# A change to a kernel

A Trainium2 kernel in raw Bass. Each change is traced through the code before it is run; then its result is given, and at the end why.

## The inputs

From the reference program:

~~~python
D_MODEL = 1024
BATCH = 1
SEQ = 256
DEPTH = 2
GRID_W = 64
CTX_LEN = 256
HEAD_DIM = 64
ROPE_BASE = 10000.0
EPS = 1e-6
NEG_INF = -1e30
ATTN_SCALE = HEAD_DIM ** -0.5
Q_BLOCK = 128
CHUNK = 128
A_GROUPS = 4
A_GROUP_DIM = 128
A_WIDTH = A_GROUPS * A_GROUP_DIM
B_HEADS = 4
B_QK_WIDTH = 2 * B_HEADS * HEAD_DIM
B_V_DIM = 2 * HEAD_DIM
B_V_WIDTH = B_HEADS * B_V_DIM
KV_START = 2 * A_WIDTH + B_QK_WIDTH
EVEN_IN = 2 * A_WIDTH + 2 * B_QK_WIDTH + B_V_WIDTH
EVEN_OUT = A_WIDTH + B_V_WIDTH
C_HEADS = 16
C_KV_HEADS = 4
C_GROUP = C_HEADS // C_KV_HEADS
WINDOW = 128
C_Q_WIDTH = C_HEADS * HEAD_DIM
C_KV_WIDTH = C_KV_HEADS * HEAD_DIM
C_IN = C_Q_WIDTH + 2 * C_KV_WIDTH
FFN_HIDDEN = ((8 * D_MODEL + 3 * 256 - 1) // (3 * 256)) * 256
N_EVEN = (DEPTH + 1) // 2
N_ODD = DEPTH // 2
CHUNK_2 = 64
SWA_HEADS = 8
SWA_KV_HEADS = 2
SWA_GROUP = SWA_HEADS // SWA_KV_HEADS
SWA_WINDOW = 128
SWA_WIN_CHUNKS = (SWA_WINDOW + CHUNK_2 - 1) // CHUNK_2
RWKV_HEADS = 4
RWKV_W_RANK = 64
def setup_inputs(seed=0):
    out = dict(first_inputs(seed))
    for name, value in second_inputs(seed + 1).items():
        if name != "x":
            out[name + "_2"] = value
    return out
def setup_inputs(seed=0):
    import zlib
    import numpy as np
    out = dict(_drawn_inputs(seed))
    spreads = {}
    factors = {'norm1_g': 4.962,
     'norm2_g': 4.889,
     'sgu_b': 2.839,
     'diff_lq1': 8.0,
     'diff_lk1': 2.965,
     'diff_lq2': 2.913,
     'diff_subln_g': 6.918,
     'odd_sink': 8.0,
     'swa_sinks_2': 8.0,
     'rwkv_w_up_2': 4.546,
     'rwkv_a0_2': 8.0,
     'rwkv_k_k_2': 6.424,
     'rwkv_k_a_2': 4.824,
     'rwkv_gn_g_2': 5.117,
     'rwkv_gn_b_2': 8.0,
     'gate_bias_2': 4.828,
     'router_b_2': 5.618}
    for name, (base, spread) in spreads.items():
        noise = np.random.default_rng([zlib.crc32(name.encode()), seed]).standard_normal(out[name].shape)
        drawn = base * np.exp(spread * noise) if base else spread * noise
        out[name] = __import__('jax').numpy.asarray(drawn.astype(out[name].dtype))
    for name, factor in factors.items():
        out[name] = (out[name] * factor).astype(out[name].dtype)
    return out
~~~

## The kernel

This version passes the check below. Parts that the changes do not touch are left out, as marked.

~~~python
from contextlib import ExitStack
from itertools import product
import numpy as np
import concourse.bass as bass
from concourse import mybir
F32 = mybir.dt.float32
F32R = mybir.dt.float32r
U32 = mybir.dt.uint32
ALU = mybir.AluOpType
ACT = mybir.ActivationFunctionType
AX_X = mybir.AxisListType.X
P = 128
D = 1024
KD = D // P
T = 256
# ... lines 16 to 33 left out
CHUNK = 4
RING = 11
SPLIT = 6
AHEAD = 4
# ... lines 38 to 41 left out
BR_K = (4, 2, 2, 2)
UNITS_FFN = 2 * FH + KD
ALPHA = 4.0 ** 0.25
SCR = 23040
NARROW = 32
C_SWA, C_RWKV, C_FOX, C_DSA, C_GATE = 0, 768, 1792, 2564, 3272
# ... lines 48 to 52 left out
for _l in range(2):
# ... lines 54 to 62 left out
    at, out = 0, {}
# ... lines 64 to 67 left out
PO, NPAR = offsets(PARAM_COLS)
CO, NCON = offsets(CONST_COLS)
# ... lines 70 to 105 left out
    low = (r // 2 == c64 // 2) & (r > c64)
    high = (r // 2 == c64 // 2) & (r < c64)
# ... lines 108 to 118 left out
ADA_BATCHES = ((0, 4), (4, 8), (8, 12), (12, 16), (16, 20), (20, 24))
# ... lines 120 to 122 left out
PAIRS = [(i, j) for i in (0, 2, 3, 1) for j in range(KD)]
# ... lines 124 to 131 left out
def mixer_fill():
    order = []
    def gate(n):
        order.append(("gate", n))
    def branch(n):
# ... lines 137 to 156 left out
    branch(KD)
    assert sum(n for kind, n in order if kind == "gate") == len(PAIRS) * KD
    assert sum(n for kind, n in order if kind == "branch") == len(PAIRS)
# ... lines 160 to 165 stand in the diff
    def tiles(name, idx, cols, k=KD, row=0, width=P):
        for c in cols:
            for kk in range(k):
                blocks.append((name, idx, row + kk * P, c, width))
    def group(cols):
        assert len(cols) == GROUP
        for kk in range(KD):
# ... lines 173 to 178 left out
        for kk in range(KD):
# ... lines 180 to 182 left out
        for kk in range(KD):
# ... lines 184 to 218 left out
    for l in range(2):
# ... lines 220 to 224 left out
        for kk in range(KD):
            blocks.append((w, (l,), kk * P, (C_DSA + 256, C_DSA + 640), 64))
        tiles(w, (l,), [C_FOX + 768], width=4)
        tiles(w, (l,), [C_SWA + 640])
# ... lines 229 to 245 stand in the diff
        if l == 0:
# ... lines 247 to 249 left out
        else:
            for e in range(EXPERTS):
                starts.append(len(blocks) // CHUNK)
                for q in range(UNITS):
                    for kk in range(KD):
                        for name in ("exp_w1_2", "exp_w3_2"):
                            for f in range(2 * q, min(2 * q + 2, FH)):
                                blocks.append((name, (0, e), kk * P, f * P, P))
                for half in range(2):
                    for f in range(FH):
# ... lines 260 to 266 stand in the diff
            return ctx.enter_context(nc.sbuf_tensor(name, [P, *shape], dt))
        def sem(name):
            return ctx.enter_context(nc.semaphore(name))
        with ExitStack() as streaming:
            ring = streaming.enter_context(nc.sbuf_tensor("ring", [P, RING, CHUNK * P], F32))
            WH = streaming.enter_context(nc.sbuf_tensor("WH", [P, SPLIT, CHUNK * P], F32R))
            WL = streaming.enter_context(nc.sbuf_tensor("WL", [P, SPLIT, CHUNK * P], F32R))
        with ExitStack() as weighing:
            weighing.enter_context(nc.sbuf_tensor("under_slots", [P, (RING + 2 * SPLIT) * CHUNK * P], F32))
            YEH = weighing.enter_context(nc.sbuf_tensor("YEH", [P, 2, D], F32R))
            YEL = weighing.enter_context(nc.sbuf_tensor("YEL", [P, 2, D], F32R))
        with ExitStack() as late:
            late.enter_context(nc.sbuf_tensor("under_late", [P, (RING + 2 * SPLIT) * CHUNK * P + KD * TT + NPAR + CO["rot"][0]], F32))
# ... lines 280 to 282 left out
        with ExitStack() as rounding:
            rounding.enter_context(nc.sbuf_tensor("under_rounded", [P, (RING + 2 * SPLIT) * CHUNK * P], F32))
            XR = rounding.enter_context(nc.sbuf_tensor("XR", [P, KD, TT], F32R))
        slots = sb("slots", RING + 2 * SPLIT, CHUNK * P)
        X = sb("X", KD, TT)
# ... lines 288 to 293 left out
        with ExitStack() as feed_forward:
            def ffb(name, *shape, dt=F32):
                return feed_forward.enter_context(nc.sbuf_tensor(name, [P, *shape], dt))
            AH, AL = ffb("AH", KD, TT, dt=F32R), ffb("AL", KD, TT, dt=F32R)
            HH, HL = ffb("HH", FH, TT, dt=F32R), ffb("HL", FH, TT, dt=F32R)
            SQ, RS = ffb("SQ", KD, TT), ffb("RS", TT)
            TMP = ffb("TMP", 2, TT)
        with ExitStack() as projecting:
            PH = projecting.enter_context(nc.sbuf_tensor("PH", [P, KD, TT], F32R))
            projecting.enter_context(nc.sbuf_tensor("gap0", [P, 4096], F32))
            CL = projecting.enter_context(nc.sbuf_tensor("CL", [P, KD, TT], F32R))
            CH1 = projecting.enter_context(nc.sbuf_tensor("CH1", [P, KD, T], F32R))
            PL = projecting.enter_context(nc.sbuf_tensor("PL", [P, KD, TT], F32R))
        with ExitStack() as routing:
            def rtb(name, *shape, dt=F32):
                return routing.enter_context(nc.sbuf_tensor(name, [P, *shape], dt))
# ... lines 310 to 323 left out
        with ExitStack() as ending:
            ending.enter_context(nc.sbuf_tensor("under_tokens", [P, 2 * KD * TT], F32))
# ... lines 326 to 328 left out
        AHN, ALN, HHN, HLN = narrow(AH), narrow(AL), narrow(HH), narrow(HL)
        PHN, PLN, CLN = narrow(PH), narrow(PL), narrow(CL)
        EARLY_HI, EARLY_LO = (buffer[:, :, NARROW:NARROW + T + 2] for buffer in (AH, AL))
# ... lines 332 to 337 stand in the diff
        ROWS_EVEN, ROWS_ODD = bank[6], bank[7]
# ... lines 339 to 343 left out
        def pr(name, a=0, b=None):
            lo, hi = PO[name]
            return par[:, lo + a:(hi if b is None else lo + b)]
        def cn(name, a=0, b=None):
            lo, hi = CO[name]
# ... lines 349 to 399 left out
        CAT2 = A[:, :, :].rearrange("p a b -> p (a b)")[:, 0:2560].rearrange("p (a b) -> p a b", a=10)
# ... lines 401 to 454 left out
        w_loaded = [sem(f"w_loaded{i}") for i in range(RING)]
        w_taken, w_read = sem("w_taken"), sem("w_read")
# ... lines 457 to 461 left out
        a_lo = sem("a_lo")
        gemm_done, gemm_free = sem("gemm_done"), sem("gemm_free")
        w_hi, split_begun = sem("w_hi"), sem("split_begun")
# ... lines 465 to 470 left out
        n_sq, n_mm, n_root, n_x, n_a = sem("norm_sq"), sem("norm_mm"), sem("norm_root"), sem("norm_x"), sem("norm_a")
        n_mean, n_c, n_sum = sem("norm_mean"), sem("norm_centred"), sem("norm_sum")
        n_first = sem("norm_first_sum")
        n_out = sem("norm_written")
# ... lines 475 to 478 left out
        at_s, at_m, at_e, at_n = sem("att_scores"), sem("att_max"), sem("att_exp"), sem("att_normed")
# ... lines 480 to 482 left out
        ready = sem("ready")
# ... lines 484 to 505 left out
        def unit(q, k, nk, mask, sink, vals, dst, last=True, bias=None, half=None):
# ... lines 507 to 563 left out
            return slice(n * HD, (n + 1) * HD)
        def head_cols(m):
# ... lines 566 to 571 stand in the diff
                if whole(n):
                    sp.wait_ge(w_read, read_count(n) + 1)
                else:
                    sp.wait_ge(w_taken, split_index(n) + 1)
            first_par, first_con = slice(0, FIRST_PAR), slice(0, FIRST_CON)
            sp.dma_start(par[:, first_par], params[:, first_par]).then_inc(cond_in, 16)
            for s in range(RING):
                sp.dma_start(ring[:, s, :], stream[s]).then_inc(w_loaded[s], 16)
                if s == 0:
                    sp.dma_start(con[:, first_con], consts[:, first_con]).then_inc(first_in, 16)
                if s == 7:
                    sp.dma_start(X[:, :, :], xin).then_inc(x_in, 16)
# ... lines 584 to 599 left out
            for p in range(TILE_PAIRS * EXPERTS):
# ... lines 601 to 621 left out
                sp.dma_start(pair(p), experts[bass.ds(which[ROUNDS[k][0]] * TILE_PAIRS + r, 1)]).then_inc(pair_loaded[p % PAIR_SLOTS], 16)
# ... lines 623 to 626 left out
                    sp.dma_start(out[t, :, cols], ZO[:, t, cols]).then_inc(out_done, 16)
# ... lines 628 to 634 stand in the diff
                    pe.wait_ge(w_loaded[slot], 16 * (n // CHUNK // RING + 1))
                    st["free"] += 1
                return ring[:, slot, c * P:(c + 1) * P]
            def read_signal(ins):
                if st["free"]:
                    ins.then_inc(w_read, st["free"])
                    st["free"] = 0
            def mm(o, l, r, start, stop, end=False):
                ins = pe.matmul(o, l, r, start=start, stop=stop)
                if end:
                    ins.then_inc(gemm_done, 1)
                else:
                    read_signal(ins)
# ... lines 648 to 653 stand in the diff
                return bank[u % BANKS]
            def tile(rhs, k, tt, m=P):
                b = unit_begin()
                for kk in range(k):
                    w = weight(st["n"])
                    mm(b[0:m, 0:tt], w[:, 0:m], rhs(kk), kk == 0, kk == k - 1, kk == k - 1)
                    st["n"] += 1
            def split_tile(o, hi, lo, k, fresh=False, hidden=False):
                for kk in range(k):
                    if fresh:
                        pe.wait_ge(a_lo, st["alo"] + kk + 1)
# ... lines 665 to 671 left out
                    wh, wl = (W[:, s % SPLIT, c][:, 0:o.shape[0]] for W in (WH, WL))
# ... lines 673 to 680 left out
            def split_group(tts, hi, lo, fresh=True):
                units = [unit_begin()[:, 0:tt] for tt in tts]
                for kk in range(KD):
# ... lines 684 to 687 left out
                    for t, (o, tt) in enumerate(zip(units, tts)):
                        wh, wl = (W[:, s % SPLIT, t * P:(t + 1) * P] for W in (WH, WL))
# ... lines 690 to 720 left out
            def early_tile(ni, o, width, last):
                for kk in range(KD):
# ... lines 723 to 727 left out
                    wh, wl = (W[:, s % SPLIT, c] for W in (WH, WL))
                    hi, lo = EARLY_HI[:, kk, 0:width], early_lo_of(ni)[:, kk, 0:width]
# ... lines 730 to 739 left out
            def norm_step(ni, kk):
# ... lines 741 to 753 left out
                if kk == back_at:
                    for t in range(T // P):
                        pe.wait_ge(n_spread, spread_before(ni) + t + 1)
# ... lines 757 to 767 stand in the diff
            def out_projection(high, low, tt, ni):
                split_group((tt,) * GROUP, lambda kk, n: high[:, kk, 0:n], lambda kk, n: low[:, kk, 0:n])
                st["alo"] += KD
                for j in range(GROUP, KD):
# ... lines 772 to 778 stand in the diff
                    first = at == 0
                    if first:
                        pe.wait_ge(w_taken, s + 1)
                    wh, wl = (W[:, s % SPLIT, at:at + n * P] for W in (WH, WL))
                    for t, o in enumerate(units):
                        tok = slice(t * P, (t + 1) * P)
                        ins = pe.matmul(o, hi[:, kk, tok], wh, start=kk == 0, stop=False)
                        if first and t == 0:
                            ins.then_inc(split_begun, 1)
# ... lines 788 to 793 left out
            def skip_to_chunk():
                st["n"] += -st["n"] % CHUNK
            def whole_end():
                st["free"] += 1
            def ada_quad(rows, g, h):
                lo, hi = next(b for b in ADA_BATCHES if b[0] <= g < b[1])
# ... lines 800 to 812 left out
            def ada_turn(row):
                b = st["ada"]
                lo, hi = ADA_BATCHES[b]
# ... lines 816 to 866 left out
            def attention(us, kind, early, late=None):
                pairs, per = len(us) // 2, 2 if kind == "odd" else 1
# ... lines 869 to 885 left out
                            ins.then_inc(at_s, 1)
# ... lines 887 to 892 stand in the diff
                            if p >= 2:
# ... lines 894 to 931 left out
            def ready_wait():
                st["ready"] += 1
                pe.wait_ge(ready, st["ready"])
            def gates(n):
                for _ in range(n):
                    g, kk = divmod(st["gate"], KD)
# ... lines 938 to 953 stand in the diff
                ins = pe.matmul(o, hi, WHE[:, s, at:at + w], start=start, stop=False)
# ... lines 955 to 958 left out
            def dispatch():
                pe.wait_ge(gemm_free, st["u"])
                pe.wait_ge(route_tables, 2)
# ... lines 962 to 968 stand in the diff
                    for c in range(4):
                        ins = pe.transpose(bank[2 + 2 * t + dh][:, c * P:(c + 1) * P], X[:, 4 * dh + c, t * P:(t + 1) * P], ident)
# ... lines 971 to 987 left out
            def gather(g, n):
                first, count = GATHERS[g]
                b, blocks = gathered_bank(g, n), 4 // count
# ... lines 991 to 1269 left out
            whole_end()
# ... lines 1271 to 1276 stand in the diff
                projection(T, m=4, apart=True)
                split_tok_tiles(2, 1, apart=True)
                split_tok_tiles(2, 1, apart=True)
# ... lines 1280 to 1419 left out
                gates(TAIL_GATES[1])
                ready_wait()
                dup_unit(cn("blk64"), YS[:, :, :].rearrange("p a b -> p (a b)"), 512)
# ... lines 1423 to 1430 stand in the diff
                else:
                    skip_to_chunk()
                    experts()
        @block.scalar
        def _(act):
            st = dict(u=0, a=0, t=0, g=0, tmp=0, c=0, h=0, ada=0, p=0, pair=0, early=0)
            def f(o, i, fn, **kw):
                return nc.scalar.activation(o, i, fn, **kw)
            def copy_rows(rows, row):
                act.wait_ge(ada_row, st["ada"] + 1)
                f(row[:, :], rows[:, :], ACT.Copy).then_inc(ada_copied, 1)
# ... lines 1442 to 1456 left out
            def early_norm(ni, high, bias, eps, begin, limits):
                after = limits[-1]
                f(small(160, 1), pr("eps6"), ACT.Sqrt)
                for j in range(KD):
                    high_to(limits[min(j + 1, KD - 1)])
                    act.wait_ge(gemm_free, begin + j + 1)
                    if j == 0 and early_shift(ni) is not None:
                        f(EARLY_HI[:, :, SHIFT_COL], early_shift(ni), ACT.Copy)
                        f(EARLY_HI[:, :, GAIN_COL], early_gain(ni), ACT.Copy)
                    if ni < 5:
                        f(SQ[:, j, 0:T], X[:, j, 0:T], ACT.Square).then_inc(n_sq, 1)
                    f(EARLY_HI[:, j, 0:T], X[:, j, 0:T], ACT.Copy, scale=early_gain(ni)[:, j:j + 1]).then_inc(early_hi, 1)
                high_to(after + 2)
                if ni < 5:
                    norm_root(ni, T, eps)
                else:
                    high_to(after + 3)
                    for j in range(KD):
                        act.wait_ge(n_c, KD * (ni - 5) + j + 1)
                        f(SQ[:, j, 0:T], X[:, j, 0:T], ACT.Square).then_inc(n_sq, 1)
                    high_to(after + 6)
                    norm_root(ni, T, eps)
# ... lines 1479 to 1497 stand in the diff
                    f(token_root[:, 0:tt // P], NORM[:, 0:tt // P], ACT.Sqrt, bias=eps).then_inc(n_root, 1)
                    return
                f(RS[:, 0:tt], (NORM if ni else FIRST_NORM)[:, 0:tt], ACT.Sqrt, bias=eps).then_inc(n_root, 1)
            def norm_written(ni, tt, high, bias):
                if high is not None:
                    for j in range(KD):
                        act.wait_ge(n_x, KD * ni + j + 1)
# ... lines 1505 to 1513 left out
            def x_written(ni, bias):
                for j in range(KD):
                    act.wait_ge(n_x, KD * ni + j + 1)
                    f(X[:, j, 0:T], SQ[:, j, 0:T], ACT.Identity, bias=bias(j, 0)).then_inc(n_out, 1)
            def attention(us, kind, gates_at=None):
                pairs, per = len(us) // 2, 2 if kind == "odd" else 1
# ... lines 1520 to 1584 left out
            def diff_sqrt(n):
                h, cols = diff_part(n)
                act.wait_ge(diff_mean, n + 1)
                f(SQM[:, 4 + h, cols], DIFF(n), ACT.Sqrt, bias=pr("eps6")).then_inc(diff_root, 1)
            def diff_high(n):
                h, cols = diff_part(n)
                act.wait_ge(diff_normed, n + 1)
                f(PH[:, 4 + h, cols], CAT0[:, 4 + h, cols], ACT.Copy).then_inc(a_hi, 1)
            def gates(l, n):
                for p in range(st["p"], st["p"] + n):
                    i, j = PAIRS[p]
                    g = l * len(PAIRS) + p
                    act.wait_ge(gate_mm, g + 1)
                    if slot_before(p) is not None and slot_before(p) >= 0:
# ... lines 1599 to 1607 stand in the diff
                        act.wait_ge(split_begun, s - SPLIT + 2)
                    f(WH[:, s % SPLIT, :], ring[:, c % RING, :], ACT.Copy).then_inc(w_hi, 1)
                    st["c"] += 1
# ... lines 1611 to 1750 left out
            tail = ffn(0, 2, TT)
# ... lines 1752 to 1758 left out
            for j in range(KD):
                act.wait_ge(at_out, 16 + 2 * (j + 1))
                f(CH1[:, j, :], CAT1[:, j, :], ACT.Copy).then_inc(a_hi, 1)
# ... lines 1762 to 1770 stand in the diff
                act.wait_ge(fox_e, l + 1)
                f(FC[0:4, 3, :], FC[0:4, 3, :], ACT.Ln, bias=1.0).then_inc(fox_ln, 1)
# ... lines 1773 to 1796 left out
                for j in range(KD):
                    act.wait_ge(gate_used, l * len(PAIRS) + len(PAIRS) - KD + j + 1)
                    f(PLN[:, j, 0:T], ACC[:, j, :], ACT.Copy, scale=0.5).then_inc(a_hi, 1)
# ... lines 1800 to 1807 left out
                if l == 0:
                    st["u"] = UB[l]["ffn"]
                    tail = ffn(4, 2, T, between, early=True)
# ... lines 1811 to 1826 stand in the diff
            def free(ins):
# ... lines 1828 to 1844 left out
            def norm(ni, tt, gain, shift, high, low, gains_of=None, between=None):
# ... lines 1846 to 1850 left out
                if 0 < ni < 5:
# ... lines 1852 to 1855 left out
                    root = NORM
                else:
                    link(V.reciprocal(RS[:, 0:tt], RS[:, 0:tt]))
                    root = RS
# ... lines 1860 to 1863 left out
                dst = X if shift is None else SQ
                lows = 0
                for j in range(KD + 1):
# ... lines 1867 to 1876 left out
                    upto = j + 1 if between is not None and j < AHEAD else j
# ... lines 1878 to 1889 left out
            def early_norm(ni, gain, shift, high, low, after, dsts, finals=None):
                u0 = st["u"]
                low_to(after + 2)
                sums = RS[:, 0:T] if ni < 5 else RS[:, T:2 * T]
                if ni >= 5:
                    dve.wait_ge(n_mean, ni - 4)
                    for j in range(KD):
                        V.tensor_tensor(X[:, j, 0:T], X[:, j, 0:T], MEAN[:, 0:T], ALU.subtract).then_inc(n_c, 1)
                    low_to(after + 3)
                    for j in range(1, KD):
                        dve.wait_ge(n_sq, KD * ni + j + 1)
                        if j > 1:
                            dve.wait_ge(n_square_sum, (KD - 1) * (ni - 5) + j - 1)
                        V.tensor_tensor(sums, SQ[:, 0, 0:T] if j == 1 else sums, SQ[:, j, 0:T],
                                        ALU.add).then_inc(n_square_sum, 1)
                    low_to(after + 6)
                dve.wait_ge(n_root, ni + 1)
                link(V.reciprocal(token_root[:, 0:T // P], token_root[:, 0:T // P]))
                for t in range(T // P):
                    V.tensor_scalar(sums[:, t * P:(t + 1) * P], ident, token_root[:, t:t + 1], float(D),
                                    ALU.mult, ALU.mult).then_inc(n_spread, 1)
                if ni < 5:
                    low_to(after + 4)
                dve.wait_ge(n_back, ni)
                root = RS[:, T:2 * T] if ni < 5 else RS[:, 0:T]
# ... lines 1915 to 1923 stand in the diff
                    if j % 2 == 0:
                        early_kept(ni, u0, j // 2, dsts[j // 2:j // 2 + 1])
# ... lines 1926 to 1932 stand in the diff
                    ins.then_inc(a_lo, 1)
                low_to(after + 14)
                early_centred(ni, u0, 0, dsts, finals)
            def early_low(ni, j):
# ... lines 1937 to 1942 left out
                V.scalar_tensor_tensor(early_lo_of(ni)[:, j, 0:T], X[:, j, 0:T], early_gain(ni)[:, j:j + 1],
                                       EARLY_HI[:, j, 0:T].bitcast(F32), ALU.mult, ALU.subtract).then_inc(early_lo, 1)
            def early_kept(ni, u0, n0, dsts):
                root = RS[:, T:2 * T] if ni < 5 else RS[:, 0:T]
# ... lines 1947 to 1974 left out
            def projections(k, outs, limit, ni=None, tt=T, taken=0):
                end, done = PROJ_START[k] + taken, 0
                st["c"] = max(st["c"], end)
                for d, chunks, put in outs:
                    end += chunks
                    low_to(min(PROJ_START[k] + limit, end + AHEAD))
                    b = take()[0:d.shape[0], 0:d.shape[1]]
                    free(V.tensor_copy(d, b) if put is None else put(d, b))
                    if ni is not None:
                        done += 1
                        summed(ni, tt, done - 2, st["u"] - 1)
                        if ni in EARLY and done < KD:
                            early_low(ni, done - 2)
                if ni is not None:
                    summed(ni, tt, KD - 1, st["u"])
                    if ni in EARLY:
                        early_low(ni, KD - 2)
                        early_low(ni, KD - 1)
# ... lines 1993 to 1997 left out
            def grouped(j):
                return KD if j == 0 else 0 if j < GROUP else 2
# ... lines 2000 to 2019 left out
            def attention(us, kind):
                diff, pairs = kind == "even", len(us) // 2
# ... lines 2022 to 2037 left out
                def copy_out(p):
# ... lines 2039 to 2044 stand in the diff
                            V.tensor_tensor(CL[:, 0:4, :], CAT0[:, 0:4, :], PH[:, 0:4, :].bitcast(F32),
                                            ALU.subtract).then_inc(a_lo, 4)
# ... lines 2047 to 2066 left out
                    if s:
                        normalise(s - 1)
# ... lines 2069 to 2074 stand in the diff
                st["g"] += pairs
            def branches(l, n):
                for p in range(st["p"], st["p"] + n):
                    i, j = PAIRS[p]
                    b, kept = take()[:, 0:T], gate_slot(p)
                    dve.wait_ge(gate_kept, l * len(PAIRS) + p + 1)
# ... lines 2081 to 2355 left out
            def residual_parts(j, b, tt, gate):
                for s in range(tt // T):
                    cols = slice(s * T, (s + 1) * T)
                    if gate is None:
                        ins = V.tensor_tensor(X[:, j, cols], X[:, j, cols], b[:, cols], ALU.add)
                    elif gate is ALPHA:
                        ins = V.scalar_tensor_tensor(X[:, j, cols], X[:, j, cols], ALPHA, b[:, cols], ALU.mult, ALU.add)
                    else:
# ... lines 2364 to 2369 stand in the diff
                src = ADA[:, at + 2 * lo:at + 2 * hi].rearrange("p (j s) -> p j s", s=2)
                bias = pr(f"ada_b{l}", lo, hi).unsqueeze(2).broadcast_to([P, hi - lo, 2])
                link(V.tensor_tensor(mod[:, l, lo:hi, :], src, bias, ALU.add))
# ... lines 2373 to 2486 left out
            early_norm(3, lambda j, s: modg[:, 3, j, s:s + 1], lambda j, s: mod[:, 1, 24 + j, s:s + 1], AHN, ALN,
# ... lines 2488 to 2494 stand in the diff
                tiles_ += [x[:, j, :] for x in (FQ, FK, DQ, DQI) for j in range(2)] + [DKI[:, 0, :]]
# ... lines 2496 to 2685 left out
                link(V.tensor_tensor(YC, YC, BON, ALU.add))
# ... lines 2687 to 2692 stand in the diff
                    branches(l, 1)
                    if j >= 2:
                        merged_low(l, j - 2)
# ... lines 2696 to 2705 stand in the diff
                    early_norm(5, lambda j, s: pr("ln1g_0", j, j + 1), lambda j, s: pr("ln1b_0", j, j + 1), AHN, ALN,
                               FFN_START[4] + AHEAD, early_hidden_tiles(range(2)))
# ... lines 2708 to 2710 left out
                if l == 0:
                    ffn(4, 2, T, 6, None, first=ALPHA, early=5)
                    settled()
# ... lines 2714 to 2720 stand in the diff
    u = 20 + 8 + 4 + KD + 2 * UNITS_FFN
# ... lines 2722 to 2747 left out
def down_chunks(j):
# ... lines 2749 to 2764 stand in the diff
TURNED_AT = {5: 0, 9: 1, 13: 2, 17: 3, 21: 4}
# ... lines 2766 to 2773 left out
    return sum(tiles_of(n) for n in range(k))
# ... lines 2775 to 2814 left out
    at = TILE_PAIRS * rounds.index(k)
# ... lines 2816 to 2824 left out
    return gathered_units(g) - (4 if g else 0)
# ... lines 2826 to 2833 stand in the diff
    a = {k: np.asarray(v) for k, v in inputs.items()}
    plan = stream_plan()[0]
    chunks = len(plan) // CHUNK
    stream = np.zeros((chunks, P, CHUNK * P), np.float32)
    for n, blk in enumerate(plan):
# ... lines 2839 to 2842 left out
        dst = stream[n // CHUNK, :, (n % CHUNK) * P:(n % CHUNK + 1) * P]
# ... lines 2844 to 2852 left out
    def put(name, v):
        lo, hi = PO[name]
# ... lines 2855 to 2875 left out
    for l in range(2):
# ... lines 2877 to 2884 left out
        lo, hi = PO[f"fbias_{l}"]
# ... lines 2886 to 2889 left out
    rows = np.stack([a["ln_g_2"][1, 1], a["ln_b_2"][1, 1]])[None]
# ... lines 2891 to 2897 stand in the diff
    r = run(nc, [arrays], core_ids=[0])
    y = r.results[0]["out"]
    return np.ascontiguousarray(y.reshape(1, T, D))
~~~

## The check

Each version is built for the chip and then run in the instruction-level simulator with its race detector on. The run must end, and the outputs must be finite and agree with the reference within bounds. A version can fail by a data race, a semaphore race, a deadlock, NaN or inf, wrong values, a read of memory that it has not written, or a refusal by the build. The simulator fills memory that was never written with NaN and refuses most reads of bytes that still belong to an earlier tile.

## Change 1, to the kernel above

~~~diff
--- before.py
+++ after.py
@@ -160,6 +160,7 @@
     return order
 def stream_plan():
     blocks, starts, projections = [], [], []
+    gate_chunks_of, branch_chunks_of = [], []
     def pad():
         while len(blocks) % CHUNK:
             blocks.append(None)
@@ -229,17 +230,23 @@
         for kk in range(KD):
             blocks.append((w, (l,), kk * P, (C_DSA + 320, C_DSA + 704), (64, 4)))
         wide(w, (l,), C_FOX + 512, 2)
-        gates = [(i, j, kk) for i, j in PAIRS for kk in range(KD)]
-        branches = list(PAIRS)
+        gate_blocks = [(w, (l,), kk * P, C_GATE + i * D + j * P, P) for i, j in PAIRS for kk in range(KD)]
+        gate_at, pair = 0, 0
+        gate_chunks_of.append([])
+        branch_chunks_of.append([])
         for kind, n in mixer_fill():
             if kind == "gate":
-                for i, j, kk in gates[:n]:
-                    blocks.append((w, (l,), kk * P, C_GATE + i * D + j * P, P))
-                gates = gates[n:]
-            else:
-                for i, j in branches[:n]:
-                    tiles("w_branch_2", (l,), [j * P], BR_K[i], sum(BR_K[:i]) * P)
-                branches = branches[n:]
+                for _ in range(n):
+                    if gate_at % CHUNK == 0:
+                        gate_chunks_of[l].append(len(blocks) // CHUNK)
+                        blocks += gate_blocks[gate_at:gate_at + CHUNK]
+                    gate_at += 1
+                continue
+            run = [("w_branch_2", (l,), (sum(BR_K[:i]) + kk) * P, j * P, P) for i, j in PAIRS[pair:pair + n] for kk in range(BR_K[i])]
+            pair += n
+            branch_chunks_of[l] += range(len(blocks) // CHUNK, (len(blocks) + len(run) + CHUNK - 1) // CHUNK)
+            blocks += run
+            pad()
         pad()
         projections.append(len(blocks) // CHUNK)
         outward("w_out_2", (l,))
@@ -260,7 +267,7 @@
                         for c in range(KD // 2):
                             blocks.append(("exp_w2_2", (0, e), f * P, half * 512 + c * P, P))
     pad()
-    return blocks, starts, projections
+    return blocks, starts, projections, gate_chunks_of, branch_chunks_of
 def build(nc, stream, experts, params, consts, xin, final_rows, out):
     with ExitStack() as ctx:
         def sb(name, *shape, dt=F32):
@@ -332,6 +339,8 @@
         SHIFT_COL, GAIN_COL = T, T + 1
         A = sb("A", KD, TT)
         S = sb("S", SCR)
+        XL = sb("XL", KD, T, dt=F32R)
+        XRN = XR[:, :, 0:T]
         bank = [ctx.enter_context(nc.psum_tensor(f"bank{i}", [P, 512], F32)) for i in range(8)]
         NORM, ADA = bank[6], bank[7]
         FIRST_NORM = bank[5]
@@ -566,6 +575,7 @@
             h = 2 * (m % 2) + m // 4
             return slice(h * 64, (h + 1) * 64)
         block = ctx.enter_context(nc.Block())
+        unit_blocks, step_blocks = [], []
         @block.sync
         def _(sp):
             def slot_left(n):
@@ -628,7 +638,7 @@
             sp.wait_ge(out_done, 16 * 4)
         @block.tensor
         def _(pe):
-            st = dict(n=0, u=0, a=0, t=0, g=0, s=0, h=0, ada=0, p=0, alo=0, free=0, ready=0, gate=0)
+            st = dict(layer=0, branch=0, n=0, u=0, a=0, t=0, g=0, s=0, h=0, ada=0, p=0, alo=0, free=0, ready=0, gate=0)
             def weight(n):
                 slot, c = (n // CHUNK) % RING, n % CHUNK
                 if c == 0:
@@ -648,6 +658,7 @@
                 return ins
             def unit_begin():
                 u = st["u"]
+                unit_blocks.append(st["gate"])
                 if u >= BANKS:
                     pe.wait_ge(gemm_free, u - BANKS + 1)
                 st["u"] += 1
@@ -757,11 +768,11 @@
                         ins = pe.matmul(NORM[:, t * P:(t + 1) * P], cn("mean_d"), sums[:, t * P:(t + 1) * P], start=True, stop=True)
                     ins.then_inc(n_back, 1)
             def projection_group(*tts, apart=False):
-                hi, lo = (PHN, PLN) if apart else (PH, PL)
+                hi, lo = (XRN, XL) if apart else (PH, PL)
                 split_group(tts, lambda kk, tt: hi[:, kk, 0:tt], lambda kk, tt: lo[:, kk, 0:tt])
                 st["alo"] += KD
             def projection(tt, m=P, fresh=False, apart=False):
-                hi, lo = (PHN, PLN) if apart else (PH, PL)
+                hi, lo = (XRN, XL) if apart else (PH, PL)
                 split_tile(unit_begin()[0:m, 0:tt], lambda kk: hi[:, kk, 0:tt], lambda kk: lo[:, kk, 0:tt], KD, fresh)
                 if fresh:
                     st["alo"] += KD
@@ -772,7 +783,7 @@
                     split_tile(unit_begin()[:, 0:tt], lambda kk: high[:, kk, 0:tt], lambda kk: low[:, kk, 0:tt], KD)
                 norm_end(ni, tt)
             def split_tok_tiles(tiles, n, apart=False):
-                hi, lo = (PHN, PLN) if apart else (PH, PL)
+                hi, lo = (XRN, XL) if apart else (PH, PL)
                 units = [unit_begin()[:, 0:n * P] for _ in range(tiles)]
                 for kk in range(KD):
                     at, s = st["n"] % CHUNK * P, st["s"]
@@ -887,6 +898,8 @@
                 scores(0)
                 for p in range(pairs + 2):
                     early(p)
+                    if kind == "second":
+                        step_blocks.append(st["gate"])
                     if 1 <= p <= pairs:
                         if kind != "odd":
                             pe.wait_ge(at_n, a0 + 2 * p)
@@ -938,16 +951,34 @@
                     if kk == 0 and g >= 2:
                         pe.wait_ge(gate_kept, g - 1)
                     o = bank[6 + g % 2][:, 0:T]
-                    ins = pe.matmul(o, weight(st["n"]), X[:, kk, 0:T], start=kk == 0, stop=kk == KD - 1)
+                    k, at = divmod(st["gate"], CHUNK)
+                    c = split_index(gate_chunk(k))
+                    wh, wl = (W[:, c % SPLIT, at * P:(at + 1) * P] for W in (WH, WL))
+                    if at == 0:
+                        pe.wait_ge(w_taken, c + 1)
+                    ins = pe.matmul(o, wh, XRN[:, kk, :], start=kk == 0, stop=False)
+                    if at == 0:
+                        ins.then_inc(split_begun, 1)
+                    read_signal(pe.matmul(o, wh, XL[:, kk, :], start=False, stop=False))
+                    ins = pe.matmul(o, wl, XRN[:, kk, :], start=False, stop=kk == KD - 1)
                     if kk == KD - 1:
                         ins.then_inc(gate_mm, 1)
-                    else:
-                        read_signal(ins)
-                    st["n"] += 1
                     st["gate"] += 1
             def branches(n):
                 for i, j in PAIRS[st["p"]:st["p"] + n]:
-                    tile(lambda kk: CAT2[:, sum(BR_K[:i]) + kk, :], BR_K[i], T)
+                    b = unit_begin()
+                    for kk in range(BR_K[i]):
+                        k, at = divmod(st["branch"], CHUNK)
+                        c = BRANCH_CHUNKS[st["layer"]][k]
+                        if at == 0:
+                            pe.wait_ge(w_loaded[c % RING], 16 * (c // RING + 1))
+                        mm(b[:, 0:T], ring[:, c % RING, at * P:(at + 1) * P], CAT2[:, sum(BR_K[:i]) + kk, :],
+                           kk == 0, kk == BR_K[i] - 1, kk == BR_K[i] - 1)
+                        st["branch"] += 1
+                        st["free"] += at == CHUNK - 1
+                if st["branch"] % CHUNK:
+                    st["branch"] += -st["branch"] % CHUNK
+                    st["free"] += 1
                 st["p"] += n
             def passes(p, at, w, o, hi, lo, start, stop, begins):
                 s = split_pair(p) % PAIR_SPLIT
@@ -962,7 +993,7 @@
                 pe.matmul(bank[5][:, 0:P], ONES[:, :], BEFORE[:, :], start=True, stop=True).then_inc(slot_mm, 1)
                 rw = pr("router_w").rearrange("p (k e) -> p k e", k=KD)
                 for kk in range(KD):
-                    pe.wait_ge(n_out, 2 * KD + kk + 1)
+                    pe.wait_ge(n_out, KD + kk + 1)
                     ins = pe.matmul(bank[6][0:EXPERTS, 0:T], rw[:, kk, :], X[:, kk, 0:T], start=kk == 0, stop=kk == KD - 1)
                 ins.then_inc(router_mm, 1)
                 def turn_x(t, dh):
@@ -1271,6 +1302,8 @@
             out_projection(CH1, CLN, T, 3)
             ffn(2, T, 4, early=3)
             for l in range(2):
+                st["layer"], st["branch"] = l, 0
+                st["free"] += 1
                 early_group(4 + 2 * l)
                 for j in range(EARLY_TILES, 22):
                     projection(T, fresh=j == EARLY_TILES, apart=True)
@@ -1423,8 +1456,7 @@
                 gates(TAIL_GATES[2])
                 ready_wait()
                 branches(KD)
-                skip_to_chunk()
-                whole_end()
+                st["n"], st["s"] = PROJ_START[5 + 2 * l] * CHUNK, split_index(PROJ_START[5 + 2 * l])
                 out_projection(PLN, CLN, T, 5 + 2 * l)
                 if l == 0:
                     ffn(2, T, 6, early=5)
@@ -1479,19 +1511,17 @@
                 high_to(after + 9)
                 for j in range(KD):
                     act.wait_ge(n_x, KD * ni + j + 1)
-                    if j < KD - 1:
+                    if ni in (3, 5) and j < KD - 1:
                         act.wait_ge(early_used, (KD - 1) * (ni - EARLY[0]) + j + 1)
-                    else:
+                    elif ni in (3, 5):
                         act.wait_ge(gemm_done, begin + KD + EARLY_TILES)
                     if bias is None:
-                        f(high[:, j, 0:T], X[:, j, 0:T], ACT.Copy).then_inc(n_a, 1)
+                        f(high[:, j, 0:T], SQ[:, j, 0:T], ACT.Copy).then_inc(n_a, 1)
                     else:
                         f(high[:, j, 0:T], SQ[:, j, 0:T], ACT.Identity, bias=bias(j, 0)).then_inc(n_a, 1)
                     if j % 2:
                         high_to(after + 10 + j // 2)
                 high_to(after + 14)
-                if ni >= 6:
-                    x_written(ni, bias)
             def norm_root(ni, tt, eps):
                 act.wait_ge(n_mm, ni + 1)
                 if early_root(ni):
@@ -1599,9 +1629,15 @@
                         act.wait_ge(gate_used, l * len(PAIRS) + slot_before(p) + 1)
                     f(gate_slot(p), bank[6 + g % 2][:, 0:T], ACT.Tanh, scale=0.5,
                       bias=pr(f"gate_b_{l}", i * KD + j, i * KD + j + 1)).then_inc(gate_kept, 1)
+                    gate_high(l, 2 * (p + 1) + SPLIT - 1)
                 st["p"] += n
+            def gate_high(l, k):
+                high_to(GATE_CHUNKS[l][min(k, len(GATE_CHUNKS[l])) - 1] + 1)
             def high_to(upto):
                 while st["c"] < min(upto, CHUNKS):
+                    if whole(st["c"]):
+                        st["c"] += 1
+                        continue
                     c, s = st["c"], split_index(st["c"])
                     act.wait_ge(w_loaded[c % RING], 16 * (c // RING + 1))
                     if s >= SPLIT:
@@ -1762,9 +1798,10 @@
             early_norm(3, AHN, norm_sh(1, 1), pr("eps6"), begin=st["u"], limits=project_limits(3))
             st["u"] += KD
             tail = ffn(2, 2, T, early=True)
-            early_norm(4, PHN, None, pr("eps6"), **tail)
+            early_norm(4, XRN, None, pr("eps6"), **tail)
             for l in range(2):
                 high_to(PROJ_START[4 + 2 * l] + IN_CHUNKS)
+                gate_high(l, SPLIT - 1)
                 SINK = lambda h: pr(f"sinks_{l}", h, h + 1)
                 act.wait_ge(fox_pre, l + 1)
                 f(FC[0:4, 3, :], FC[0:4, 2, :], ACT.Exp).then_inc(fox_e, 1)
@@ -1811,16 +1848,27 @@
                 else:
                     experts()
                     return
-                early_norm(6, PHN, lambda j, s: pr("ln2b_0", j, j + 1), pr("eps5"), **tail)
+                early_norm(6, XRN, lambda j, s: pr("ln2b_0", j, j + 1), pr("eps5"), **tail)
         @block.vector
         def _(dve):
             V = nc.vector
-            st = dict(u=0, a=0, g=0, tmp=0, chain=0, c=0, h=0, p=0, pair=0)
+            st = dict(u=0, a=0, g=0, tmp=0, chain=0, c=0, h=0, p=0, pair=0, gate=0, step=0)
             def link(ins):
                 st["chain"] += 1
                 ins.then_inc(dve_chain, 1)
                 dve.wait_ge(dve_chain, st["chain"])
+            def gate_low(blocks, begun):
+                upto = min(-(-blocks // CHUNK), -(-begun // CHUNK) + SPLIT - 2)
+                while st["gate"] < upto:
+                    c = gate_chunk(st["gate"])
+                    s = split_index(c)
+                    dve.wait_ge(w_hi, s + 1)
+                    V.tensor_tensor(WL[:, s % SPLIT, :], ring[:, c % RING, :], WH[:, s % SPLIT, :].bitcast(F32),
+                                    ALU.subtract).then_inc(w_taken, 1)
+                    st["gate"] += 1
             def take():
+                u = st["u"]
+                gate_low(unit_blocks[min(u + 1, len(unit_blocks) - 1)], unit_blocks[u])
                 dve.wait_ge(gemm_done, st["u"] + 1)
                 st["u"] += 1
                 return bank[(st["u"] - 1) % BANKS]
@@ -1915,9 +1963,8 @@
                 link(V.tensor_copy(root, NORM[:, 0:T]))
                 if ni >= 5:
                     V.scalar_tensor_tensor(RS[:, T:2 * T], MEAN[:, 0:T], -1.0, root, ALU.mult, ALU.mult)
-                dst = X if shift is None else SQ
                 for j in range(KD):
-                    V.scalar_tensor_tensor(dst[:, j, 0:T], X[:, j, 0:T], gain(j, 0), root, ALU.mult, ALU.mult).then_inc(n_x, 1)
+                    V.scalar_tensor_tensor(SQ[:, j, 0:T], X[:, j, 0:T], gain(j, 0), root, ALU.mult, ALU.mult).then_inc(n_x, 1)
                     if j % 2:
                         low_to(after + 5 + j // 2 if ni < 5 else after + 7 + j // 4)
                 for j in range(KD):
@@ -1926,7 +1973,7 @@
                     low_to(after + 9 + j // 2)
                     dve.wait_ge(n_a, KD * ni + j + 1)
                     if shift is None:
-                        ins = V.tensor_tensor(low[:, j, 0:T], X[:, j, 0:T], high[:, j, 0:T].bitcast(F32), ALU.subtract)
+                        ins = V.tensor_tensor(low[:, j, 0:T], SQ[:, j, 0:T], high[:, j, 0:T].bitcast(F32), ALU.subtract)
                     else:
                         ins = V.scalar_tensor_tensor(low[:, j, 0:T], SQ[:, j, 0:T], shift(j, 0),
                                                      high[:, j, 0:T].bitcast(F32), ALU.add, ALU.subtract)
@@ -2039,6 +2086,9 @@
                     dve.wait_ge(at_o, g0 + p + 1)
                     V.tensor_copy(us[2 * p + 1]["dst"], pv_bank(kind)[:, 0:P]).then_inc(at_out, 1)
                 for s in range(len(us)):
+                    if kind == "second" and s % 2 == 0:
+                        at = st["step"] + s // 2
+                        gate_low(step_blocks[at + 1], step_blocks[at])
                     if diff:
                         if s == 6:
                             dve.wait_ge(a_hi, 1)
@@ -2069,6 +2119,9 @@
                     if s >= 5 and s % 2:
                         copy_out((s - 5) // 2)
                 normalise(len(us) - 1)
+                if kind == "second":
+                    gate_low(step_blocks[st["step"] + pairs + 1], step_blocks[st["step"] + pairs])
+                    st["step"] += pairs + 2
                 copy_out(pairs - 2)
                 copy_out(pairs - 1)
                 st["a"] += len(us)
@@ -2364,6 +2417,9 @@
                         ins = V.scalar_tensor_tensor(X[:, j, cols], b[:, cols], gate(j, s), X[:, j, cols],
                                                      ALU.mult, ALU.add)
                 return ins
+            def residual_joined(j, b):
+                link(V.scalar_tensor_tensor(X[:, j, 0:T], XRN[:, j, :].bitcast(F32), ALPHA, b, ALU.mult, ALU.add))
+                return V.scalar_tensor_tensor(X[:, j, 0:T], XL[:, j, :].bitcast(F32), ALPHA, X[:, j, 0:T], ALU.mult, ALU.add)
             def modulation(l, lo, hi):
                 n = 2 * (hi - lo)
                 at = ada_col(12 * l)
@@ -2488,7 +2544,7 @@
                        FFN_START[2] + AHEAD, early_hidden_tiles(range(2)))
             ffn(2, 2, T, 4, lambda j, s: mod[:, 1, 40 + j, s:s + 1], early=3)
             settled()
-            early_norm(4, lambda j, s: pr("final_g", j, j + 1), None, PHN, PLN, PROJ_START[4] + AHEAD,
+            early_norm(4, lambda j, s: pr("final_g", j, j + 1), None, XRN, XL, PROJ_START[4] + AHEAD,
                        [SQ_[:, j, :] for j in range(GROUP)])
             for l in range(2):
                 tiles_ = [SQ_[:, j, :] for j in range(4)] + [SK[:, 0, :]] + [RP[:, j, :] for j in range(8)]
@@ -2687,6 +2743,7 @@
                 link(V.tensor_tensor(CAT2[:, 4:6, :], YC, GV, ALU.mult))
                 go()
                 assert st["u"] == UB[l]["merge"], (st["u"], UB)
+                gate_low(len(PAIRS) * KD * (l + 1), len(PAIRS) * KD * (l + 1))
                 st["c"] = PROJ_START[5 + 2 * l]
                 for j in range(KD):
                     low_to(PROJ_START[5 + 2 * l] + j // 2 + 1)
@@ -2696,10 +2753,9 @@
                 for j in (KD - 2, KD - 1):
                     merged_low(l, j)
                 if l:
-                    dve.wait_ge(n_out, 2 * KD)
                     V.tensor_scalar(BEFORE[:, :], cn("causal", 0, P), NEG / 2, None, ALU.is_lt).then_inc(route_tables, 1)
                     V.memset(ONES[:, :], 1.0).then_inc(route_tables, 1)
-                projections(5 + 2 * l, [(X[:, j, 0:T], grouped(j), lambda d, b, j=j: residual_parts(j, b, T, ALPHA))
+                projections(5 + 2 * l, [(X[:, j, 0:T], grouped(j), lambda d, b, j=j: residual_joined(j, b))
                                         for j in range(KD)], 16 + AHEAD, 5 + 2 * l, T)
                 settled()
                 if l == 0:
@@ -2714,7 +2770,7 @@
                 else:
                     experts()
                     return
-                early_norm(6, lambda j, s: pr("ln2g_0", j, j + 1), lambda j, s: pr("ln2b_0", j, j + 1), PHN, PLN,
+                early_norm(6, lambda j, s: pr("ln2g_0", j, j + 1), lambda j, s: pr("ln2b_0", j, j + 1), XRN, XL,
                            PROJ_START[6] + AHEAD, early_hidden_tiles(range(2)), [SQ_[:, j, :] for j in range(GROUP)])
 IDLE = {1: (4, 1, 5), 2: (4, 1, 5), 7: (2, 1, 4)}
 def _unit_bases():
@@ -2749,16 +2805,17 @@
     return gate_chunks(FH) - 2 + -(-FH * (j + 1) // CHUNK)
 UB = _unit_bases()
 PART_CHUNKS = down_chunks(KD - 1)
-FFN_START, PROJ_START = stream_plan()[1:]
+FFN_START, PROJ_START, GATE_CHUNKS, BRANCH_CHUNKS = stream_plan()[1:]
 FIRST_EXPERT = FFN_START[6]
 CHUNKS = FIRST_EXPERT
 IN_CHUNKS = 54
-WHOLE = [(0, PROJ_START[0]), (PROJ_START[0] + 40, PROJ_START[1]), (PROJ_START[2] + 24, PROJ_START[3])]
-WHOLE += [(PROJ_START[4 + 2 * _l] + IN_CHUNKS, PROJ_START[5 + 2 * _l]) for _l in range(2)]
+WHOLE = [list(range(lo, hi)) for lo, hi in ((0, PROJ_START[0]), (PROJ_START[0] + 40, PROJ_START[1]),
+                                            (PROJ_START[2] + 24, PROJ_START[3]))] + BRANCH_CHUNKS
+WHOLE_SET = {c for w in WHOLE for c in w}
 def whole(c):
-    return any(lo <= c < hi for lo, hi in WHOLE)
+    return c in WHOLE_SET
 def read_count(c):
-    return sum(min(c + 1, hi) - lo + (c >= hi) for lo, hi in WHOLE if lo <= c)
+    return sum(sum(n <= c for n in w) + (c > w[-1]) for w in WHOLE if w[0] <= c)
 HALF_STEPS = {3: range(0, 4), 7: range(4, 8), 11: range(8, 12), 15: range(12, 16), 19: range(16, 20), 21: (20, 21),
               24: (22, 23, 24), 27: (25, 26, 27), 30: (28, 29, 30), 32: (31, 32)}
 UNIT_AT = {3: 0, 7: 1, 11: 2, 15: 3, 19: 4, 21: 5}
@@ -2826,8 +2883,10 @@
 def pair_slot(p):
     s = 2 * (p % PAIR_SLOTS)
     return s if s < RING - 1 else s + 1
+def gate_chunk(k):
+    return (GATE_CHUNKS[0] + GATE_CHUNKS[1])[k]
 def split_index(c):
-    return c - sum(hi - lo for lo, hi in WHOLE if lo < c)
+    return c - sum(n < c for n in WHOLE_SET)
 def kernel(**inputs):
     import concourse.bacc as bacc
     from concourse.bass_utils import run_bass_kernel_spmd as run
@@ -2891,7 +2950,7 @@
     experts = stream[FIRST_EXPERT:].reshape(-1, 2, P, CHUNK * P).transpose(0, 2, 1, 3).reshape(-1, P, 2 * CHUNK * P)
     arrays = {"stream": stream[:FIRST_EXPERT], "experts": np.ascontiguousarray(experts), "params": par, "consts": constants(), "xin": np.ascontiguousarray(xin),
               "final_rows": np.ascontiguousarray(np.broadcast_to(rows, (P, 2, D)))}
-    nc = bacc.Bacc("TRN2", target_bir_lowering=False, num_devices=1)
+    nc = bacc.Bacc("TRN2", target_bir_lowering=False, num_devices=1, dynamic_dma_scratch_size=8192)
     aps = [nc.dram_tensor(k, v.shape, F32, kind="ExternalInput").ap() for k, v in arrays.items()]
     out = nc.dram_tensor("out", (2, P, D), F32, kind="ExternalOutput").ap()
     build(nc, *aps, out)
~~~

### Trace

1. Hunks in order.
- `stream_plan`: gate blocks are emitted in whole chunks, each branch run is padded, and two chunk lists are returned.
- `XL` (F32R, KD x T) and `XRN = XR[:, :, 0:T]` are new; `unit_blocks` and `step_blocks` are recorded by the tensor queue.
- Projections from `PHN, PLN` move to `XRN, XL`.
- Gates become three split passes (`w_taken`, `split_begun`); branches take their chunks from `BRANCH_CHUNKS` (`w_loaded`, `w_read`).
- The router's `n_out` count drops by KD; `free` gets one extra per layer; `n` and `s` are set before the output projection.
- ScalarE `early_norm` writes `XRN` from `SQ`, its `early_used` wait is limited to ni 3 and 5, and `x_written` goes; `gate_high` is new.
- VectorE gains `gate_low`, `SQ` as the common destination and `residual_joined`; the `n_out` wait goes.
- `WHOLE` becomes lists; the DMA scratch is 8192.

2. Space. `XL` is 8 x 256 x 4 = 8192 bytes per partition. The scratch carve-out is 16 KiB by the Trainium skill's SBUF page, and 16384 - 8192 = 8192 bytes come back. Growth and return balance in bytes, so no new overflow is visible.

3. Where is `XR`? `under_rounded` covers (RING + 2*SPLIT)*CHUNK*P floats. After that scope closes, `slots` takes the same size and `X` follows with the same shape as `XR`. So `XRN` is an F32R view of the same bytes as `X[:, :, 0:T]`, under the name `XR`. Is it written as F32R before matmuls use it? `f(high[:, j, 0:T], SQ[:, j, 0:T], ACT.Copy)` with `high = XRN` writes it, and VectorE writes `XL` afterwards.

4. Does overwriting `X` destroy a pending read? VectorE reads `X[:, j]` into `SQ[:, j]` and increments `n_x`; ScalarE waits for `KD * ni + j + 1` before it writes that column. `early_low` reads of `X` stand earlier on the vector queue. For ni = 6, squares of the centred `X` precede `n_root`. The low part reads `SQ` and the high part after `n_a`. These waits close the reuse.

5. Is the dropped `early_used` wait still needed for ni 4 and 6? It kept `PHN` from overwriting `EARLY_HI`, since `PH` and `AH` begin at one address. The high part now lands in `X[:, :, 0:T]`, which the early matmuls do not take as their operand, so that hazard has gone with the move.

6. `n_out`. The removed early `x_written` supplied KD increments for ni = 6, and the router falls from `2 * KD + kk + 1` to `KD + kk + 1`. The removed vector wait guarded ScalarE's last read of `SQ` in `x_written`; VectorE now waits on `n_a` for the corresponding high read. Other users of `n_out` are left out.

7. Gate arithmetic. There are 32 pairs, so 256 blocks, 64 chunks per layer. `st["gate"]` runs on over both layers: block 0 gives k = 0, at = 0; block 130 gives k = 32, at = 2; block 256 gives k = 64, the first entry of `GATE_CHUNKS[1]`. `start=kk == 0` opens a gate on its first pass, and only the third pass at kk = 7 has stop and increments `gate_mm`. Both operands are F32R.

8. Is a `WH` or `WL` slot overwritten while PE reads it? For split chunk s ScalarE waits `split_begun` >= s - SPLIT + 2, so chunk s - 5 has completed its first matmul. The tensor page states matmuls complete in program order, so chunk s - 6 is fully read. VectorE waits `w_hi` >= s + 1 before `WL`, and inherits that order. PE waits `w_taken` >= c + 1.

9. Can ScalarE run too far ahead? Initially `gate_high(l, 5)` reaches local index 4, which needs the last projection chunk begun (local -1). After gate p it reaches index `2p + 6`, needing local chunk 2p + 1 begun; gate p uses 2p and 2p + 1 and its `gate_mm` was already waited. For p = 0 that is chunk 1; p = 15, chunk 31; p = 31 is clamped at 63. No cycle comes from these counts.

10. Can VectorE stall in `gate_low` before `gemm_done`? With 16 blocks begun and many needed, upto is 4 + 4 = 8, last index 7. ScalarE after gate 1 has reached 8. With 21 begun, upto is 10, index 9; ScalarE after gate 1 has 8 and needs gate 2, whose blocks stop at 23. Its chunk 5 was among earlier splits, and this demand exists only if the next unit follows at least block 36, so PE issues these blocks before that unit. Whether PE meets a vector-dependent wait in between that closes a cycle lies partly in left-out lines. The final `gate_low` reaches 64*(l + 1) exactly.

11. Is the `w_taken` order kept? In `projections`, `low_to` reaches start + 54 for the last output before its `take()`, so projection chunks precede gate chunks. `st["c"]` jumps to `PROJ_START[5 + 2 * l]` after all gates.

12. Branch release. `read_count(n) + 1` needs one more than the chunks through n. The layer's extra `st["free"] += 1` supplies that one, then each finished or padded chunk adds one. For the 24 chunks, finished or padded, the total is 25, and `read_count` past the list gives 24 + 1. A run's pending count goes on the next pass with `read_signal`, such as the second gate matmul, or the next branch matmul that is not an end. PE order makes that signal follow the reads. The removed `whole_end` is replaced by the initial one.

13. List indices. `unit_blocks` gains an entry per `unit_begin`, at the value of `st["u"]`. Attention appends pairs + 2 steps; the vector code uses up to `step + pairs + 1` and advances pairs + 2. The tensor block stands before the vector block, so both lists are filled first.

14. `residual_joined` forms ALPHA*high + b in place over the identical address, with `link` before the second term reads it; the second adds ALPHA*low. That reconstructs the normalised value, and both gate and projection reads precede it through the merged branches.

15. The riskiest new access is VectorE's `WL` write under a lookahead ring. `split_begun` through `w_hi` closes its reuse, and the `SPLIT - 2` limit bounds the wait. Semantics, counts and space agree; a hidden scheduling cycle is the main remaining risk. The forecast is a pass.

Verdict before the run: it passes the check (chance of passing: 77 in 100).

### Result

The version passed the check. It also gave the right result on a Trainium2 chip.

## Why change 1 passed

A near version failed with a data race:

~~~text
RaceCondition: Single-core race (core 0)
WRITE(CL) without proper synchronization with prior op READ(S) which is PE instruction #572, but this WRITE is only synchronized with PE instructions through #571.
Prior Instruction I-4928 :  PE Matmult wait:S[att_exp]>=4 out=[dt.float32@bank2_set:[[512, 128], [1, 256]]] in=[dt.float32@S_set+2304:[[23040, 64], [1, 256]], dt.float32@S_set+384:[[23040, 64], [1, 128]]] start_tensor_calc=True stop_tensor_calc=True tile_size=(64, 128) tile_position=(0, 0)  update:S[att_scores]++1
[cut]
~~~

From that version to this one (the hunks that bear on the fault; 4 others are left out):

~~~diff
--- before.py
+++ after.py
@@ -340,8 +338,8 @@
         EARLY_HI, EARLY_LO = (buffer[:, :, NARROW:NARROW + T + 2] for buffer in (AH, AL))
         SHIFT_COL, GAIN_COL = T, T + 1
+        A = sb("A", KD, TT)
+        S = sb("S", SCR)
         XL = sb("XL", KD, T, dt=F32R)
         XRN = XR[:, :, 0:T]
-        A = sb("A", KD, TT)
-        S = sb("S", SCR)
         bank = [ctx.enter_context(nc.psum_tensor(f"bank{i}", [P, 512], F32)) for i in range(8)]
         NORM, ADA = bank[6], bank[7]
~~~

It holds because `XL` is allocated after `S`, so `A` and `S` keep their place relative to `PH`, `gap0` and `CL`. `PH`, `gap0`, `CL` are in a scope that closes before `A = sb("A", KD, TT)`, so they overlay `A` and `S`.

`TT` is not printed; taking 512 (from `tt // T`) and the overlay and `A` starting together, in floats: `PH` 0–4096, `gap0` 4096–8192, `CL` 8192–12288. `A` takes 0–4096 and `S` starts at 4096, so `CL` covers `S` offsets 4096–8192.

The near version put the 2048-float `XL` before `A`. `S` then started at 6144 and `CL` covered offsets 2048–6144. The message's PE matmul reads `S_set+2304`, 256 floats: inside that range, outside the passing one. The `CL` write was ordered only through PE instruction #571, the reader is #572. The message does not identify the writer; likely it is `V.tensor_tensor(CL[:, 0:4, :], ...)`, covering 2048–4096 there.

The deciding rule: one address read or written under one name and then written by another engine under another needs a wait, and the waits here fit one fixed overlay. The overlay comes from the code, the unordered pair from the message. The four other hunks are not printed and the message does not point to them; their own effect was not run.

The trace in hindsight. The forecast was right, but no step met the risk that the near run shows: step 2 balanced 8192 bytes and never asked where `XL` stands relative to `A` and `S`. Step 15 names the `WL` ring as riskiest; its counts in steps 8 to 10 hold when recounted (`split_begun` s-4, last indices 4, 2p+6, 7 and 9). Step 6 is incomplete: it names only the read of `SQ`, while `x_written` also wrote `X`, which the old `residual_parts` read after the removed wait; `residual_joined` reads `XRN` and `XL` instead. Step 10 left a hidden cycle open, step 6 the other `n_out` users, and step 14 assumed reads in left-out branch lines. The pass settles these for the simulator; the correct chip run shows no fault there on the chip.

To carry over. When a buffer is added to a kernel whose scoped buffers overlay later allocations, work out which addresses move and which named pairs then overlap, not only whether the total fits.
